# A change to a kernel

A Trainium2 kernel in raw Bass. Each change is traced through the code before it is run; then its result is given, and at the end why.

## The inputs

From the reference program:

~~~python
D_MODEL = 1024
BATCH = 1
SEQ = 1024
DEPTH = 1
N_META = 16
D_INNER = 2 * D_MODEL
D_ATTN = D_INNER // 4
D_CONV = D_INNER // 4
D_SSM = D_INNER // 2
ATTN_HEADS = 4
ATTN_QK_DIM = D_ATTN // (2 * ATTN_HEADS)
ATTN_V_DIM = 2 * ATTN_QK_DIM
SCONV_WIDTH = 3
SSM_HEAD_DIM = 64
SSM_HEADS = D_SSM // SSM_HEAD_DIM
SSM_GROUPS = 4
SSM_STATE = 128
SSM_CONV_WIDTH = 4
SSM_CONV_DIM = D_SSM + 2 * SSM_GROUPS * SSM_STATE
CHUNK = 128
N_PAD = CHUNK - N_META
NORM_EPS = 1e-5
MASK_VALUE = -1e30
IN_SPLIT_SIZES = (D_ATTN, D_ATTN, D_ATTN, D_ATTN,
                  D_CONV, D_CONV, D_CONV, D_CONV,
                  D_SSM, SSM_CONV_DIM, SSM_HEADS)
N_IN = sum(IN_SPLIT_SIZES)
IN_SPLIT_POINTS = tuple(int(s) for s in np.cumsum(IN_SPLIT_SIZES)[:-1])
kernel_name = "hybrid_diffattn_shortconv_ssd_meta"
_drawn_inputs = setup_inputs
def setup_inputs(seed: int = 0) -> dict:
    key = jax.random.key(seed)
    ks = jax.random.split(key, 16)
    nrm = jax.random.normal
    dt0 = jnp.exp(jax.random.uniform(ks[11], (DEPTH, SSM_HEADS), minval=math.log(1e-3), maxval=math.log(1e-1)))
    return {
        "x": nrm(ks[0], (BATCH, SEQ, D_MODEL), jnp.float32),
        "meta_tokens": nrm(ks[1], (N_META, D_MODEL), jnp.float32),
        "norm_w": 1.0 + 0.02 * nrm(ks[2], (DEPTH, D_MODEL), jnp.float32),
        "w_in": nrm(ks[3], (DEPTH, D_MODEL, N_IN), jnp.float32) * D_MODEL ** -0.5,
        "w_out": nrm(ks[4], (DEPTH, D_INNER, D_MODEL), jnp.float32) * D_INNER ** -0.5,
        "attn_lambda": 0.1 * nrm(ks[5], (DEPTH, 4, ATTN_QK_DIM), jnp.float32),
        "attn_norm_w": 1.0 + 0.02 * nrm(ks[6], (DEPTH, ATTN_V_DIM), jnp.float32),
        "sconv_w": nrm(ks[7], (DEPTH, SCONV_WIDTH, D_CONV), jnp.float32) * SCONV_WIDTH ** -0.5,
        "ssm_conv_w": nrm(ks[8], (DEPTH, SSM_CONV_WIDTH, SSM_CONV_DIM), jnp.float32) * SSM_CONV_WIDTH ** -0.5,
        "ssm_conv_b": 0.02 * nrm(ks[9], (DEPTH, SSM_CONV_DIM), jnp.float32),
        "ssm_a_log": jnp.log(jax.random.uniform(ks[10], (DEPTH, SSM_HEADS), minval=1.0, maxval=16.0)),
        "ssm_dt_bias": dt0 + jnp.log(-jnp.expm1(-dt0)),
        "ssm_d": 1.0 + 0.02 * nrm(ks[12], (DEPTH, SSM_HEADS), jnp.float32),
        "ssm_norm_w": 1.0 + 0.02 * nrm(ks[13], (DEPTH, D_SSM), jnp.float32),
        "final_norm_w": 1.0 + 0.02 * nrm(ks[14], (D_MODEL,), jnp.float32),
    }
def setup_inputs(seed=0):
    import zlib
    import numpy as np
    out = dict(_drawn_inputs(seed))
    spreads = {}
    factors = {'norm_w': 2.699,
     'attn_lambda': 23.9,
     'attn_norm_w': 64.0,
     'ssm_conv_b': 29.152,
     'ssm_d': 64.0,
     'ssm_norm_w': 39.976,
     'final_norm_w': 8.251}
    for name, (base, spread) in spreads.items():
        noise = np.random.default_rng([zlib.crc32(name.encode()), seed]).standard_normal(out[name].shape)
        drawn = base * np.exp(spread * noise) if base else spread * noise
        out[name] = __import__('jax').numpy.asarray(drawn.astype(out[name].dtype))
    for name, factor in factors.items():
        out[name] = (out[name] * factor).astype(out[name].dtype)
    return out
~~~

## The kernel

This version passes the check below. Parts that the changes do not touch are left out, as marked.

~~~python
import math
from contextlib import ExitStack
import numpy as np
import concourse.bass as bass
from concourse import mybir
F32 = mybir.dt.float32
F32R = mybir.dt.float32r
BF16 = mybir.dt.bfloat16
ALU = mybir.AluOpType
ACT = mybir.ActivationFunctionType
AX = mybir.AxisListType
P = 128
D = 1024
T = 1024
META = 16
L = META + T
PIECES = 3
PW = 348
LP = PIECES * PW
KD = D // P
N_IN = 7184
HEADS = 4
QK = 64
QB = T // P
CH = QB + 1
SH = 16
R = SH // HEADS
HD = 64
GW = R * HD
XB = 4
OB = 4
XT = D // P
KO = 2 * D // P
HALF = D // 2
EPS = 1e-5
LAM_INIT = 0.8 - 0.6 * math.exp(-0.3 * 0)
MASK = -1e30
O_TOP = 2.0 ** 64
C_Q, C_K, C_V, C_G, C_CB, C_CC, C_CH, C_GC = (512 * n for n in range(8))
C_Z, C_XS, C_B, C_C, C_DT = 4096, 5120, 6144, 6656, 7168
TILES = [(C_Q, P), (C_K, P), (C_V, P), (C_G, P), (C_XS, GW), (C_XS + P, GW), (C_B, P), (C_C, P),
         (C_Z, GW), (C_Z + P, GW), (C_CB, P), (C_CC, P), (C_CH, P), (C_GC, P)]
NT = len(TILES)
(TQ, TK, TV, TG, TXS0, TXS1, TB, TC, TZ0, TZ1, TCB, TCC, TCH, TGC) = range(NT)
PZ = TZ0 * PIECES
PPI = (NT - 2) * PIECES + QB
def first_piece(t):
    return t * PIECES if t <= TZ0 else PZ + QB + (t - TCB) * PIECES
def tile_of(p):
    return divmod(p, PIECES) if p < PZ else (TCB + (p - PZ - QB) // PIECES, (p - PZ - QB) % PIECES)
R_CW, R_CB, R_SW, R_SN, R_NW, R_AN, R_END = 0, 64, 80, 92, 100, 108, 109
def half_pieces(tiles, d):
    units = [[] for _ in range(len(tiles) * PIECES * 2)]
    tail = [[] for _ in range(6)]
    places = units + tail
    n = 0
    for t in tiles:
        units[n] += [("load", t + 2, d), ("split", t + 1, d)]
        if t == TXS0:
            units[n].append(("params", 0, d))
        for tc in range(PIECES):
            p = first_piece(t) + tc
            units[n].append(("project", (p, 0), d))
            units[n + 1] += [("project", (p, 1), d), ("piece", p, d)]
            n += 2
        if TXS0 <= t <= TC:
            for tap in range(4):
                places[n - 1 + tap].append(("taps", (t, tap), d))
            places[n + 3].append(("gate_taps", t, d))
        if t == TGC:
            for part in range(5):
                places[n - 1 + part].append(("conv", part, d))
    return units, tail
def ahead():
    out = [("load", 0, 1)]
    units = half_pieces([TQ, TK, TV], 1)[0]
    beside = {4: "dt", 7: "dt_cum", 9: "dt_stat", 11: "dt_row"}
    def pieces(n):
        for _ in range(n):
            at = len(done)
            if at in beside:
                out.append((beside[at], 0, 1))
            out.extend(units[at])
            done.append(at)
    done = []
    for r in range(-3, CH):
        if r == 0:
            out.append(("parameters", 0, 1))
        for name, lead in (("x_square", 3), ("x_mean", 2), ("x_power", 2), ("x_scale", 1), ("x_turn", 1), ("x_load", 1 + XB),
                           ("x_prod", 0), ("x_high", 0), ("x_low", 0)):
            if 0 <= r + lead < CH and not (name == "x_load" and r + lead < XB):
                out.append((name, r + lead, 1))
        if r == -1:
            out.append(("w_dt", 0, 1))
        if r == 1:
            out.append(("load", 1, 1))
            out.append(("lambda", 0, 1))
        if r == 2:
            out.append(("lambda_out", 0, 1))
        if r == 3:
            out.append(("split", 0, 1))
        if r == 5:
            out.append(("dt_piece", 0, 1))
            pieces(1)
        if r == 6:
            pieces(1)
        if r == 7:
            out.append(("dt_piece", 1, 1))
    out.append(("dt_piece", 2, 1))
    pieces(len(units) - len(done))
    return out
def schedule(last):
    out = []
    def add(name, arg=0, d=0):
        if not (last and d):
            out.append((name, arg, d))
    def ahead(name, t, d):
        add(name, t % NT, d + t // NT)
    def filler(units, slots):
        state = [0, 0.0]
        def fill(weight=1.0):
            state[1] += weight
            while state[0] < len(units) and state[0] < len(units) * state[1] / slots - 1e-9:
                emit(units[state[0]])
                state[0] += 1
        return fill
    def emit(unit):
        for name, arg, d in unit:
            if name in ("load", "split"):
                ahead(name, arg, d)
            else:
                add(name, arg, d)
# ... lines 133 to 219 left out
PAUSE = 4
ATT_FILL = (2, 2, 2, 2, 2, 2, 2, 2, 0)
SCAN_FILL = (1,) * 8 + (1.5, 1.5, 0)
LAST_FILL = (1,) * 9 + (0, 0)
BODY = schedule(False)
LAST = schedule(True)
AHEAD = ahead()
DVE_OWN = 82
class Chain:
    def __init__(self, sem, per):
        self.sem, self.per, self.base, self.n, self.before = sem, per, 0, 0, None
    def begin(self, i):
        if self.before is None:
            self.before = self.n
        self.base, self.n = self.before + i * self.per, 0
    def end(self):
        assert self.n == self.per, self.n
    def __call__(self, eng, ins):
        self.n += 1
        ins.then_inc(self.sem, 1)
        eng.wait_ge(self.sem, self.base + self.n)
def tiles_of(tc):
    return -(-(min((tc + 1) * PW, L) - META) // P) + 1
def token_cols(c):
    return (0, META) if c == 0 else (META + P * (c - 1), META + P * c)
def build(nc, x, meta_tokens, norm_w, w_in, w_out, attn_lambda, attn_norm_w, sconv_w, ssm_conv_w,
# ... lines 246 to 250 left out
    with ExitStack() as ctx:
        def sb(name, shape, dt=F32):
            return ctx.enter_context(nc.sbuf_tensor(name, shape, dt))
        def sem(name):
            return ctx.enter_context(nc.semaphore(name))
        u_hi = sb("u_hi", [P, KD, LP], F32R)
        u_lo = sb("u_lo", [P, KD, LP], F32R)
        w_raw = sb("w_raw", [P, 2, KD, P])
        w_hi = sb("w_hi", [P, 2, KD, P], F32R)
        w_lo = sb("w_lo", [P, 2, KD, P], F32R)
        work = sb("work", [P, 12528])
        taken = [0]
        def part(n):
            taken[0] += n
            return work[:, taken[0] - n:taken[0]]
        q_map = [part(LP), part(LP)]
        k_t = part(LP)
        v_t = part(LP)
        gate = part(LP)
        prob_flat = part(2 * L)
# ... lines 271 to 281 left out
        assert OB * T <= 4 * LP and OB * T + QB * D <= taken[0] <= 12528
        y_hi = u_hi[:, :, :].rearrange("p k n -> p (k n)")[:, 0:OB * T].rearrange("p (b n) -> p b n", b=OB)
        y_lo = u_lo[:, :, :].rearrange("p k n -> p (k n)")[:, 0:OB * T].rearrange("p (b n) -> p b n", b=OB)
        wo_raw = w_raw[:, :, :, :].rearrange("p b k n -> p (b k n)").rearrange("p (b n) -> p b n", b=OB)
        wo_hi = w_hi[:, :, :, :].rearrange("p b k n -> p (b k n)").rearrange("p (b n) -> p b n", b=OB)
# ... lines 287 to 321 left out
        rows = conv_g[:, 0:P]
        w_dt = conv_g[:, P:P + KD * SH].rearrange("p (k n) -> p k n", k=KD)
        par = sb("par", [P, R_END])
        par_cw = sb("par_cw", [P, 4, 4])
# ... lines 326 to 333 left out
        n_lam = sb("n_lam", [P, 1])
        wd_hi = sb("wd_hi", [P, KD, SH], F32R)
        wd_lo = sb("wd_lo", [P, KD, SH], F32R)
        dt_bias = conv_g[0:SH, 3 * P:3 * P + 1]
        a_bc = sb("a_bc", [P, SH])
# ... lines 339 to 344 left out
        def few(n):
            used[0] += n
            assert used[0] <= 128
            return small[:, used[0] - n:used[0]]
# ... lines 349 to 367 left out
        ps = ctx.enter_context(nc.psum_tensor("ps", [P, 8, 512], F32))
        pb = [ps[:, 0, :], ps[:, 1, :]]
        s_ps = ps[:, 2:5, :].rearrange("p b n -> p (b n)")
        t_ps = [ps[:, 5, :], ps[:, 6, :]]
        o_ps = ps[:, 7, :]
        x_ps = [ps[:, 2, :], ps[:, 3, :]]
        y_ps = [ps[:, 4, :], ps[:, 5, :]]
        st_ps = ps[:, 6, :]
        yt_ps = ps[:, 7, :]
        dt_ps = [ps[:, 4, :], ps[:, 7, :], ps[:, 4, :]]
        u_ps = [ps[:, 2:4, :].rearrange("p b n -> p (b n)"), ps[:, 5:7, :].rearrange("p b n -> p (b n)")]
        params_in = sem("params_in")
        x_in = [sem(f"x_in{b}") for b in range(XB)]
        consts = sem("consts")
        x_sq = sem("x_sq")
        x_ms = sem("x_ms")
        x_rs = sem("x_rs")
        x_n = sem("x_n")
        x_tr = sem("x_tr")
        u_prod = sem("u_prod")
        u_hi_ok = sem("u_hi_ok")
        u_lo_ok = sem("u_lo_ok")
        par_tr = sem("par_tr")
        par_ok = sem("par_ok")
        lam_sum = sem("lam_sum")
        lam_exp = sem("lam_exp")
        lam_row = sem("lam_row")
        lam_pe = sem("lam_pe")
        lam_ok = sem("lam_ok")
        dt_pe = sem("dt_pe")
        wd_hi_ok = sem("wd_hi_ok")
        wd_lo_ok = sem("wd_lo_ok")
        rows_in = sem("rows_in")
        dt_row_ok = sem("dt_row_ok")
        dt_tr = sem("dt_tr")
        dt_x = sem("dt_x")
        dt_e = sem("dt_e")
        adt_ok = sem("adt_ok")
        cum_pe = sem("cum_pe")
        acum_ok = sem("acum_ok")
        acum_tr = sem("acum_tr")
        acum_row = sem("acum_row")
        acum_st = sem("acum_st")
        stat_x = sem("stat_x")
# ... lines 412 to 460 left out
        y_gated = sem("y_gated")
# ... lines 462 to 491 left out
        def _(eng):
            def load_x(r):
                if r >= XB:
                    eng.wait_ge(x_tr, r - XB + 1)
                n = META if r == 0 else P
                src = meta_tokens if r == 0 else x_rows[(r - 1) * P:r * P, :]
                eng.dma_start(x_buf[r % XB][0:n, 0:D], src).then_inc(x_in[r % XB], 16)
            for guard in primed:
                eng.sem_inc(guard, 1)
# ... lines 501 to 520 left out
            def load_out(half, k, b):
                eng.dma_start(y_raw[:, b, :], y_dram[bass.ds(k * P, P), :]).then_inc(yw_in[b], 16)
                eng.dma_start(wo_raw[:, b, :], w_out_rows[bass.ds(k * P, P), half * HALF:(half + 1) * HALF]).then_inc(yw_in[b], 16)
            def iteration(i, steps):
                for step, a, d in steps:
                    it = i + d
                    if step == "load":
                        at, by = TILES[a]
                        eng.wait_ge(w_lo_ok, it * NT + a + 1)
                        eng.dma_start(w_raw[:, a % 2, :, :], w_in_t[:, :, bass.ds(it * by + at, P)]).then_inc(w_in_ok[a % 2], 16)
                    elif step == "x_load":
                        load_x(a)
                    elif step == "dt_row":
                        eng.wait_ge(acum_row, 1)
                        eng.dma_start(acum_dram, dt_rows).then_inc(acum_st, 16)
                    elif step == "store_attn":
                        eng.wait_ge(attn_ok, it * QB + QB + 1)
                        eng.dma_start(y_dram[bass.ds(it * P, P), :], gate[:, META:L]).then_inc(attn_st, 16)
                    elif step == "conv" and a == 4:
                        eng.wait_ge(convg_ok, it + 2)
                        eng.dma_start(y_dram[bass.ds(it * P + HEADS * P, P), :], conv_y[:, :]).then_inc(convg_st, 16)
                    elif step == "decay":
                        eng.wait_ge(seg_ok, it * QB + max(a - 2, 0) + 1)
                        eng.dma_start(acum_b[:, a % 2, :, :],
                                      acum_dram[bass.ds(it * R, R), a * P:(a + 1) * P].partition_broadcast(P)).then_inc(acum_in[a % 2], 16)
                    elif step == "store_ssm":
                        eng.wait_ge(ys_ok, it * QB + QB + 1)
                        for t in range(2):
                            eng.dma_start(y_dram[bass.ds(it * GW + (2 * HEADS + t) * P, P), :], ys[:, t, :]).then_inc(ssm_st, 16)
                    elif step == "out_load":
                        eng.wait_ge(attn_st, 16 * HEADS + 16)
                        eng.wait_ge(s_done, HEADS * 2 * QB + 1)
                        eng.wait_ge(v_tr, HEADS + 1)
                        eng.wait_ge(w_lo_ok, HEADS * NT + 2)
                        load_out(0, a, a)
# ... lines 556 to 560 left out
            def load_group(half, g):
                for b in range(OB):
                    n = half * KO + OB * g + b
                    eng.wait_ge(y_lo_ok, n - OB + 2)
                    eng.wait_ge(wo_lo_ok, n - OB + 2)
                    load_out(half, OB * g + b, b)
# ... lines 567 to 583 left out
        def _(eng):
# ... lines 585 to 598 left out
            eng.memset(m_half[:, :], -0.5).then_inc(consts, 1)
            eng.memset(u_hi[:, :, L:LP].bitcast(F32), 0.0).then_inc(consts, 1)
            eng.memset(u_lo[:, :, L:LP].bitcast(F32), 0.0).then_inc(consts, 1)
            eng.wait_ge(consts, 8)
            def power(n, to, of, rows_=P):
                return eng.tensor_tensor(to[0:rows_, n:n + 1], of[0:rows_, n:n + 1], m_half[0:rows_, :], ALU.pow)
            def low_w(n, b):
                eng.wait_ge(yw_hi, n + 1)
                eng.tensor_tensor(wo_lo[:, b, :], wo_raw[:, b, :], wo_hi[:, b, :].bitcast(F32), ALU.subtract).then_inc(wo_lo_ok, 1)
            def iteration(i, steps):
                for step, a, d in steps:
                    it = i + d
                    if step == "split":
                        eng.wait_ge(w_hi_ok, it * NT + a + 1)
                        eng.tensor_tensor(w_lo[:, a % 2, :, :], w_raw[:, a % 2, :, :],
                                          w_hi[:, a % 2, :, :].bitcast(F32), ALU.subtract).then_inc(w_lo_ok, 1)
                    elif step == "x_power":
                        eng.wait_ge(x_ms, a + 1)
                        power(a % XB, rs, ms, META if a == 0 else P).then_inc(x_rs, 1)
                    elif step == "w_dt":
                        eng.wait_ge(wd_hi_ok, 1)
                        eng.tensor_tensor(wd_lo[:, :, :], w_dt, wd_hi[:, :, :].bitcast(F32), ALU.subtract).then_inc(wd_lo_ok, 1)
                    elif step == "x_low":
                        ca, cb = token_cols(a)
                        src = (k_t, v_t)[a % 2][:, 0:KD * (cb - ca)].rearrange("p (k n) -> p k n", k=KD)
                        eng.wait_ge(u_hi_ok, a + 1)
                        eng.tensor_tensor(u_lo[:, :, ca:cb], src, u_hi[:, :, ca:cb].bitcast(F32), ALU.subtract).then_inc(u_lo_ok, 1)
                    elif step == "o_norm":
                        eng.wait_ge(o_ms_ok, it * QB + a + 2)
                        power(0, o_rs, o_ms).then_inc(o_rs_ok, 1)
                    elif step == "chunk" and a < CH - 1:
                        n = META if a == 0 else P
                        eng.wait_ge(xdt_ok, it * CH + a + 1)
                        eng.wait_ge(scan_done, it * CH + max(a - 1, 0) + 1)
                        eng.tensor_tensor(xdd[0:n, a % 2, :].rearrange("p (r d) -> p r d", r=R),
                                          xdt[0:n, a % 2, :].rearrange("p (r d) -> p r d", r=R),
                                          sg[0:n, 2, a, :].unsqueeze(2).to_broadcast([n, R, HD]), ALU.mult).then_inc(xdd_ok, 1)
                    elif step == "carry":
                        eng.wait_ge(state_ok, it * (CH - 1) + a + 1)
                        eng.tensor_tensor(state_d[:, :].rearrange("p (r d) -> p r d", r=R),
                                          state[:, :].rearrange("p (r d) -> p r d", r=R),
                                          sg[:, 4, a, :].unsqueeze(2).to_broadcast([P, R, HD]), ALU.mult).then_inc(sd_ok, 1)
                    elif step == "norm":
                        eng.wait_ge(z_ms_ok, it * QB + a + 1)
                        power(a % 2, z_rs, z_ms).then_inc(z_rs_ok, 1)
                    elif step == "out_split":
                        low_w(a, a)
            iteration(-1, AHEAD)
# ... lines 647 to 656 left out
        def _(eng):
            def high(n, b):
                eng.wait_ge(yw_in[b], (n - b) * (32 // OB) + 32)
                eng.copy(y_hi[:, b, :], y_raw[:, b, :])
                eng.copy(wo_hi[:, b, :], wo_raw[:, b, :]).then_inc(yw_hi, 1)
            def iteration(i, steps):
                for step, a, d in steps:
# ... lines 664 to 680 left out
                    elif step == "w_dt":
                        eng.wait_ge(params_in, 80)
                        eng.copy(wd_hi[:, :, :], w_dt).then_inc(wd_hi_ok, 1)
                    elif step == "x_high":
                        ca, cb = token_cols(a)
                        src = (k_t, v_t)[a % 2][:, 0:KD * (cb - ca)].rearrange("p (k n) -> p k n", k=KD)
                        eng.wait_ge(u_prod, a + 1)
                        eng.copy(u_hi[:, :, ca:cb], src).then_inc(u_hi_ok, 1)
                    elif step == "lambda":
                        eng.wait_ge(lam_sum, 1)
                        eng.activation(lam_s[:, 2:4], lam_s[:, 0:2], ACT.Exp).then_inc(lam_exp, 1)
                        eng.wait_ge(params_in, 80)
                        eng.activation(a_bc[:, :], a_bc[:, :], ACT.Exp).then_inc(lam_exp, 1)
                    elif step == "dt":
                        eng.wait_ge(dt_x, 1)
                        eng.activation(sp[:, 1, :], sp[:, 0, :], ACT.Abs).then_inc(dt_e, 1)
                        eng.wait_ge(dt_e, 1)
                        eng.activation(sp[:, 2, :], sp[:, 1, :], ACT.Exp, scale=-1.0).then_inc(dt_e, 1)
                    elif step == "dt_stat":
                        eng.wait_ge(stat_x, 1)
                        for n in (2, 3, 4):
                            ins = eng.activation(stat[:, n, :, :], stat[:, n, :, :], ACT.Exp)
                        ins.then_inc(stat_e, 1)
                    elif step == "piece":
                        t, tc = tile_of(a)
                        cols = slice(tc * PW, (tc + 1) * PW)
                        src = pb[a % 2][:, 0:PW]
                        if t not in (TK, TCH):
                            eng.wait_ge(piece_done, it * PPI + a + 2)
                        if t == TQ:
                            eng.wait_ge(s_done, it * 2 * QB + 1)
                            eng.mul(q_map[0][0:QK, cols], src[0:QK, :], QK ** -0.5)
                            eng.mul(q_map[1][QK:P, cols], src[QK:P, :], QK ** -0.5).then_inc(bank_free[a % 2], 1)
                        elif t == TV:
                            eng.wait_ge(v_tr, it + 1)
                            eng.copy(v_t[:, cols], src).then_inc(bank_free[a % 2], 1)
                        elif t == TCB:
                            eng.wait_ge(convg_ok, it + 1)
                            eng.copy(conv_b_s[:, cols], src).then_inc(bank_free[a % 2], 1)
                        elif t == TCC:
                            eng.wait_ge(convg_ok, it + 1)
                            eng.copy(conv_u[:, 2 + tc * PW:2 + (tc + 1) * PW], src).then_inc(bank_free[a % 2], 1)
                        elif t in (TG, TGC):
                            eng.activation(th_piece[:, a % 2, :], src, ACT.Tanh, scale=0.5).then_inc(th_ok, 1)
                        elif TXS0 <= t <= TC:
                            eng.wait_ge(raw_free, it * 4 + t - TXS0 + 1)
                            if t == TXS1:
                                eng.wait_ge(scan_done, it * CH + 1)
                            eng.copy(raws[(t - TXS0) % 2][:, 3 + tc * PW:3 + (tc + 1) * PW], src).then_inc(bank_free[a % 2], 1)
                    elif step == "gate_taps":
                        n = a - TXS0
# ... lines 732 to 807 left out
            def finish(t):
                eng.wait_ge(f_rs_ok, t + 1)
                eng.wait_ge(hw_ok, t + 1)
                eng.activation(h_res[:, t, 0:HALF], h_res[:, t, 0:HALF], ACT.Copy, scale=f_rs[:, t:t + 1]).then_inc(f0_ok, 1)
# ... lines 812 to 820 left out
        def _(eng):
# ... lines 822 to 829 left out
            def low_y(n, b):
                eng.wait_ge(yw_hi, n + 1)
                eng.tensor_tensor(y_lo[:, b, :], y_raw[:, b, :], y_hi[:, b, :].bitcast(F32), ALU.subtract).then_inc(y_lo_ok, 1)
            def iteration(i, steps):
                for step, a, d in steps:
                    it = i + d
                    if step == "parameters":
                        eng.wait_ge(par_tr, 1)
                        own(eng, eng.tensor_copy(par[:, :], o_ps[:, 0:R_END]))
                    elif step == "x_mean":
                        n = META if a == 0 else P
                        at = a % XB
                        eng.wait_ge(x_sq, a + 1)
                        if a >= XB:
                            eng.wait_ge(x_rs, a - XB + 1)
                        eng.tensor_scalar(ms[0:n, at:at + 1], ss[0:n, at:at + 1], 1.0 / D, EPS, ALU.mult, ALU.add).then_inc(x_ms, 1)
                    elif step == "x_scale":
                        n = META if a == 0 else P
                        at = a % XB
                        eng.wait_ge(x_rs, a + 1)
                        eng.tensor_scalar(x_buf[at][0:n, 0:D], x_buf[at][0:n, 0:D], rs[0:n, at:at + 1], None, ALU.mult).then_inc(x_n, 1)
                    elif step == "x_prod":
                        ca, cb = token_cols(a)
                        n = cb - ca
                        dst = (k_t, v_t)[a % 2][:, 0:KD * n].rearrange("p (k n) -> p k n", k=KD)
                        eng.wait_ge(x_tr, a + 1)
                        if a >= 2:
                            eng.wait_ge(u_lo_ok, a - 1)
                        eng.tensor_tensor(dst, u_ps[a % 2].rearrange("p (k n) -> p k n", k=KD)[:, :, 0:n],
                                          par[:, R_NW:R_AN].unsqueeze(2).to_broadcast([P, KD, n]), ALU.mult).then_inc(u_prod, 1)
                    elif step == "lambda":
                        own(eng, eng.tensor_scalar(a_norm[:, :], par[:, R_AN:R_END], 0.5 * (1.0 - LAM_INIT), None, ALU.mult))
                        eng.wait_ge(params_in, 80)
                        own(eng, eng.tensor_scalar(d_bc[:, :], d_bc[:, :], 0.5, None, ALU.mult))
                        own(eng, eng.tensor_tensor(lam_p[:, :, :], lam_in[:, 0:4:2, :], lam_in[:, 1:4:2, :], ALU.mult))
                        eng.tensor_reduce(lam_s[:, 0:2], lam_p[:, :, :], AX.X, ALU.add).then_inc(lam_sum, 1)
                    elif step == "lambda_out":
                        eng.wait_ge(lam_exp, 1)
                        own(eng, eng.tensor_tensor(lam_s[:, 4:5], lam_s[:, 2:3], lam_s[:, 3:4], ALU.subtract))
                        eng.tensor_scalar(lam_s[:, 5:6], lam_s[:, 4:5], LAM_INIT, -1.0, ALU.add, ALU.mult).then_inc(lam_row, 1)
                        eng.wait_ge(lam_pe, 1)
                        eng.tensor_copy(n_lam[:, :], o_ps[:, 0:1]).then_inc(lam_ok, 1)
                        eng.wait_ge(lam_ok, 1)
                    elif step == "dt_piece":
                        eng.wait_ge(dt_pe, a + 1)
                        eng.wait_ge(params_in, 80)
                        src = dt_ps[a]
                        lo = META if a == 0 else 0
                        hi = min(L - a * PW, PW)
                        at = a * PW + P - META
                        if a == 0:
                            eng.tensor_scalar(dt_rows[:, 0:META], src[0:SH, 0:META], dt_bias, None, ALU.add)
                        eng.tensor_scalar(dt_rows[:, at + lo:at + hi], src[0:SH, lo:hi], dt_bias, None, ALU.add).then_inc(dt_row_ok, 1)
                    elif step == "dt":
                        eng.wait_ge(dt_tr, 1)
                        eng.tensor_copy(sp[:, 0, :], dt_ps[0][:, 0:CH * SH]).then_inc(dt_x, 1)
# ... lines 886 to 899 left out
                        eng.scalar_tensor_tensor(sp[:, 4, :].rearrange("p (c h) -> p c h", c=CH), sp[:, 5, :].rearrange("p (c h) -> p c h", c=CH), -1.0,
                                                 a_bc[:, :].unsqueeze(1).to_broadcast([P, CH, SH]), ALU.mult, ALU.mult).then_inc(adt_ok, 1)
                    elif step == "dt_stat":
                        eng.wait_ge(cum_pe, 1)
                        eng.tensor_copy(stat[:, 1, :, :], o_ps[:, 0:CH * SH]).then_inc(acum_ok, 1)
                        eng.wait_ge(acum_ok, 1)
                        own(eng, eng.tensor_copy(stat[:, 4, :, :], o_ps[:, CH * SH:2 * CH * SH]))
                        own(eng, eng.tensor_copy(stat[:, 3, :, :], stat[:, 1, :, :]))
                        eng.tensor_tensor(stat[:, 2, :, :], stat[:, 4, :, :], stat[:, 1, :, :], ALU.subtract).then_inc(stat_x, 1)
                    elif step == "dt_row":
                        eng.wait_ge(acum_tr, 1)
                        eng.tensor_copy(dt_rows[:, 0:4 * P], ps[0:SH, 5, :])
                        eng.tensor_copy(dt_rows[:, 4 * P:8 * P], ps[0:SH, 6, :])
                        eng.tensor_copy(dt_rows[:, 8 * P:9 * P], ps[0:SH, 7, 0:P]).then_inc(acum_row, 1)
                        eng.wait_ge(stat_e, 1)
                        own(eng, eng.tensor_scalar(stat[:, 2:4, :, :], stat[:, 2:4, :, :], 0.5, None, ALU.mult))
# ... lines 916 to 932 left out
                    elif step == "piece":
                        t, tc = tile_of(a)
                        cols = slice(tc * PW, (tc + 1) * PW)
                        src = pb[a % 2][:, 0:PW]
                        done = bank_free[a % 2]
                        if t == TK:
                            eng.wait_ge(piece_done, it * PPI + a + 2)
                            eng.wait_ge(s_done, it * 2 * QB + 1)
                            eng.tensor_copy(k_t[:, cols], src).then_inc(done, 1)
                        elif t == TG:
                            eng.wait_ge(attn_st, it * 16 + 16)
                            eng.wait_ge(th_ok, it * 6 + tc + 1)
                            eng.scalar_tensor_tensor(gate[:, cols], th_piece[:, a % 2, :], 1.0, src, ALU.add, ALU.mult).then_inc(done, 1)
                        elif t == TCH:
                            eng.wait_ge(piece_done, it * PPI + a + 2)
                            eng.wait_ge(bank_free[(a - PIECES) % 2], it * (PPI // 2) + (a - PIECES) // 2 + 2)
                            c2 = slice(2 + tc * PW, 2 + (tc + 1) * PW)
                            eng.tensor_tensor(conv_u[:, c2], src, conv_u[:, c2], ALU.mult).then_inc(done, 1)
                        elif t == TGC:
                            eng.wait_ge(th_ok, it * 6 + 3 + tc + 1)
                            eng.scalar_tensor_tensor(conv_g[:, cols], th_piece[:, a % 2, :], 1.0, src, ALU.add, ALU.mult).then_inc(done, 1)
                    elif step == "taps":
                        t, j = a
                        n = t - TXS0
                        dst = (xs[:, 0, :], xs[:, 1, :], b_t, c_t)[n]
                        src = raws[n % 2]
                        if j == 0:
                            for b in range(2):
                                eng.wait_ge(bank_free[b], it * (PPI // 2) + (PIECES * (t + 1) + 1 - b) // 2 + 1)
                            own(eng, eng.tensor_scalar(dst, src[:, 0:LP], par_cw[:, 0, n:n + 1], par_cb[:, n:n + 1], ALU.mult, ALU.add))
                        else:
                            ins = eng.scalar_tensor_tensor(dst, src[:, j:j + LP], par_cw[:, j, n:n + 1], dst, ALU.mult, ALU.add)
                            if j < 3:
                                own(eng, ins)
# ... lines 967 to 1008 left out
                    elif step == "attn_out":
                        eng.wait_ge(o_tr, it * QB + a + 1)
                        ca, cb = token_cols(a + 1)
                        eng.scalar_tensor_tensor(gate[:, ca:cb], o_ps[:, 2 * P:3 * P], a_norm[:, 0:1], gate[:, ca:cb],
                                                 ALU.mult, ALU.mult).then_inc(attn_ok, 1)
                    elif step == "conv":
# ... lines 1015 to 1024 left out
                    elif step == "decay":
                        eng.wait_ge(acum_in[a % 2], it * 64 + 16 * ((a + 1) // 2))
                        eng.wait_ge(scan_done, it * CH + max(a - 1, 0) + 1)
                        for r in range(R):
                            ins = eng.tensor_scalar(lmat[:, a % 2, r, :], acum_b[:, a % 2, r, :], sg[:, 1, a, r:r + 1], 0.0,
                                                    ALU.subtract, ALU.min)
                        ins.then_inc(seg_ok, 1)
                    elif step == "chunk":
# ... lines 1033 to 1089 left out
            def add_bank(half, t):
                eng.wait_ge(out_bank, half * QB + t + 1)
                h = h_res[:, t, half * HALF:(half + 1) * HALF]
                eng.tensor_tensor(h, ps[:, t, :], h, ALU.add).then_inc(h_ok, 1)
# ... lines 1094 to 1110 left out
            def finish(t):
                eng.wait_ge(f_rs_ok, t + 1)
                eng.scalar_tensor_tensor(h_res[:, t, HALF:D], h_res[:, t, HALF:D], f_rs[:, t:t + 1], w_fin[:, HALF:D], ALU.mult, ALU.mult).then_inc(f_ok, 1)
# ... lines 1114 to 1124 left out
        def _(eng):
            def turn(dst, src, n=P):
                return eng.transpose(dst, src, ident[0:n, 0:n])
            eng.wait_ge(consts, 8)
            def project(dst, m, cols, wh, wl, ks=range(KD)):
                terms = [(wh, u_hi), (wh, u_lo), (wl, u_hi)]
                for k in ks:
                    for n, (w, u) in enumerate(terms):
                        ins = eng.matmul(dst, w[:, k, 0:m], u[:, k, cols], start=(k == 0 and n == 0), stop=(k == KD - 1 and n == 2))
                return ins
            def multiply(n, b, t, first, last):
                terms = [(y_hi, wo_hi), (y_hi, wo_lo), (y_lo, wo_hi)]
                for m, (y, w) in enumerate(terms):
                    ins = eng.matmul(ps[:, t, :], y[:, b, t * P:(t + 1) * P], w[:, b, :], start=(first and m == 0),
                                     stop=(last and m == 2), skip_group_check=True)
                return ins
            def out_tile(n, b, half, first, banks=range(QB)):
                eng.wait_ge(y_lo_ok, n + 2)
                eng.wait_ge(wo_lo_ok, n + 2)
                for t in banks:
                    if first and half == 1:
                        eng.wait_ge(h_ok, t + 1)
                    ins = multiply(n, b, t, first, False)
                if banks[-1] == QB - 1:
                    ins.then_inc(out_k, 1)
            def iteration(i, steps):
                for step, a, d in steps:
                    it = i + d
                    if step == "project":
                        p, h = a
                        t, tc = tile_of(p)
                        if (tc, h) == (0, 0):
                            eng.wait_ge(w_lo_ok, it * NT + t + 3)
                        if steps is AHEAD and h == 0:
                            eng.wait_ge(u_lo_ok, tiles_of(tc))
                        if h == 0:
                            eng.wait_ge(bank_free[p % 2], it * (PPI // 2) + p // 2 + 1)
                        ins = project(pb[p % 2][:, 0:PW], P, slice(tc * PW, (tc + 1) * PW), w_hi[:, t % 2], w_lo[:, t % 2],
                                      range(h * KD // 2, (h + 1) * KD // 2))
                        if h == 1:
                            ins.then_inc(piece_done, 1)
                    elif step == "x_turn":
                        n = META if a == 0 else P
                        eng.wait_ge(x_n, a + 1)
                        if a >= 2:
                            eng.wait_ge(u_prod, a - 1)
                        for k in range(KD):
                            ins = turn(u_ps[a % 2][:, k * P:k * P + n], x_buf[a % XB][0:n, k * P:(k + 1) * P], n)
                        ins.then_inc(x_tr, 1)
                    elif step == "dt_piece":
                        if a == 0:
                            eng.wait_ge(wd_lo_ok, 1)
                        if a == 1:
                            eng.wait_ge(lam_ok, 1)
                        if a == 2:
                            eng.wait_ge(dt_row_ok, 1)
                        eng.wait_ge(u_lo_ok, tiles_of(a))
                        project(dt_ps[a][0:SH, 0:PW], SH, slice(a * PW, (a + 1) * PW), wd_hi, wd_lo).then_inc(dt_pe, 1)
                    elif step == "dt":
                        eng.wait_ge(dt_row_ok, PIECES)
                        for c in range(CH):
                            ins = turn(dt_ps[0][:, c * SH:(c + 1) * SH], dt_rows[:, c * P:(c + 1) * P], SH)
                        ins.then_inc(dt_tr, 1)
                    elif step == "parameters":
                        eng.wait_ge(rows_in, 96)
                        turn(o_ps[:, 0:R_END], rows[0:R_END, :], R_END).then_inc(par_tr, 1)
                    elif step == "lambda_out":
                        eng.wait_ge(lam_row, 1)
                        eng.matmul(o_ps[:, 0:1], ones[0:1, :], lam_s[0:1, 5:6], start=True, stop=True).then_inc(lam_pe, 1)
                    elif step == "dt_cum":
                        eng.wait_ge(adt_ok, 1)
                        eng.wait_ge(lam_ok, 1)
                        eng.matmul(o_ps[:, 0:CH * SH], tri[:, :], sp[:, 4, :], start=True, stop=True)
                        eng.matmul(o_ps[:, CH * SH:2 * CH * SH], ones[:, :], sp[:, 4, :], start=True, stop=True).then_inc(cum_pe, 1)
                    elif step == "dt_row":
                        eng.wait_ge(acum_ok, 1)
                        eng.wait_ge(stat_x, 1)
                        for c in range(CH):
                            ins = turn(ps[0:SH, 5 + c // 4, (c % 4) * P:(c % 4 + 1) * P], stat[:, 1, c, :])
                        ins.then_inc(acum_tr, 1)
                    elif step == "turn_v":
# ... lines 1206 to 1210 left out
                        for n in range(QB):
                            turn(t_ps[n // 4][:, (n % 4) * P:(n % 4 + 1) * P], v_t[:, META + n * P:META + (n + 1) * P])
                        turn(o_ps[0:META, 0:P], v_t[:, 0:META]).then_inc(v_tr, 1)
                    elif step == "scores":
                        s, m = a
# ... lines 1216 to 1221 left out
                        eng.wait_ge(exp_ok, n + 1)
                        qa, qb = token_cols(s + 1)
                        q = q_map[m][:, qa:qb]
                        for at in range(0, (s + 1) * P, 512):
                            w = min(512, (s + 1) * P - at)
                            last = at + w == (s + 1) * P
                            eng.matmul(s_ps[:, at:at + w], q, k_t[:, META + at:META + at + w], start=True, stop=not last)
                            if last:
                                eng.matmul(s_ps[:, s * P:(s + 1) * P], ident_b[:, :], mask_b[:, :], start=False, stop=True)
                        eng.matmul(s_ps[:, (s + 1) * P:(s + 1) * P + META], q, k_t[:, 0:META], start=True, stop=True).then_inc(s_done, 1)
                    elif step == "turn":
                        eng.wait_ge(mix_ok, it * QB + a + 2)
# ... lines 1234 to 1251 left out
                    elif step == "chunk":
                        n = META if a == 0 else P
                        ca, cb = token_cols(a)
                        b = a % 2
                        if a == 0:
# ... lines 1257 to 1260 left out
                        for t in range(2):
                            turn(x_ps[b][0:n, t * P:(t + 1) * P], xs[:, t, ca:cb])
                        ins = turn(x_ps[b][0:n, 2 * P:3 * P], b_t[:, ca:cb])
                        if a > 0:
                            ins = eng.matmul(x_ps[b][:, 3 * P:4 * P], b_t[:, ca:cb], c_t[:, ca:cb], start=True, stop=True)
                        ins.then_inc(x_done, 1)
                    elif step == "z":
                        p = PZ + a - 1
                        ca, cb = token_cols(a)
                        if a == 1:
                            eng.wait_ge(w_lo_ok, it * NT + TZ1 + 2 + 1)
                        eng.wait_ge(bank_free[p % 2], it * (PPI // 2) + p // 2 + 1)
                        terms = [(u_hi, w_hi), (u_hi, w_lo), (u_lo, w_hi)]
                        for k in range(KD):
                            for n, (u, w) in enumerate(terms):
                                ins = eng.matmul(pb[p % 2][:, 0:GW], u[:, k, ca:cb], w[:, :, k, :], start=(k == 0 and n == 0), stop=(k == KD - 1 and n == 2))
                        ins.then_inc(piece_done, 1)
                    elif step == "scan":
                        n = META if a == 0 else P
                        ca, cb = token_cols(a)
                        b = a % 2
                        if a == 0:
                            eng.wait_ge(attn_ok, it * QB + QB + 1)
                        if a > 0:
                            eng.wait_ge(y_gated, it * QB + max(a - 2, 0) + 1)
                            eng.wait_ge(g_ok, it * QB + a + 1)
                            for r in range(R):
                                eng.matmul(y_ps[b][:, r * HD:(r + 1) * HD], lmat[:, b, r, :], xdt[:, b, r * HD:(r + 1) * HD], start=True, stop=True)
                            eng.wait_ge(state_ok, it * (CH - 1) + a + 1)
                            ins = eng.matmul(y_ps[b][:, GW:2 * GW], c_t[:, ca:cb], state[:, :], start=True, stop=True)
                        if a < CH - 1:
                            eng.wait_ge(xdd_ok, it * (CH - 1) + a + 2)
                            eng.wait_ge(x_free, it * CH + a + 2)
                            ins = eng.matmul(st_ps[:, 0:GW], b_n[0:n, b, :], xdd[0:n, b, :], start=True, stop=True)
                        ins.then_inc(scan_done, 1)
                    elif step == "out_begin":
                        for b in range(2):
                            eng.wait_ge(bank_free[b], HEADS * PPI // 2 + 1)
                        eng.wait_ge(x_free, HEADS * CH + 1)
                        for b in range(2):
                            out_tile(b, b, 0, b == 0, range(QB // 2))
                    elif step == "ssm_out":
                        eng.wait_ge(y_n_ok, it * QB + a)
                        eng.wait_ge(ys_ok, it * QB + a - 1 + 1)
                        turn(yt_ps[:, 0:P], y_n[:, a % 2, 0:P])
                        turn(yt_ps[:, P:2 * P], y_n[:, a % 2, P:2 * P]).then_inc(y_tr, 1)
            iteration(-1, AHEAD)
            with eng.Fori(0, HEADS - 1) as i:
                iteration(i, BODY)
            iteration(HEADS - 1, LAST)
            eng.wait_ge(y_gated, HEADS * QB + 1)
            eng.wait_ge(ys_ok, HEADS * QB + 1)
            for half in range(2):
                for b in range(OB):
                    out_tile(half * KO + b, b, half, b == 0, range(QB // 2 if half == 0 and b < 2 else 0, QB))
                with eng.Fori(1, KO // OB - 1) as g:
                    for b in range(OB):
                        out_tile(half * KO + OB * g + b, b, half, False)
                at = (half + 1) * KO - OB
                for b in range(OB - 2):
                    out_tile(at + b, b, half, False)
                eng.wait_ge(y_lo_ok, at + OB + 1)
                eng.wait_ge(wo_lo_ok, at + OB + 1)
                for t in range(QB):
                    for b in range(OB - 2, OB):
                        ins = multiply(at + b, b, t, False, b == OB - 1)
                    ins.then_inc(out_bank, 1)
_INS = ["x", "meta_tokens", "norm_w", "w_in", "w_out", "attn_lambda", "attn_norm_w", "sconv_w", "ssm_conv_w",
        "ssm_conv_b", "ssm_a_log", "ssm_dt_bias", "ssm_d", "ssm_norm_w", "final_norm_w"]
def kernel(**inputs):
# ... lines 1331 to 1334 left out
    for name in _INS:
        a = np.ascontiguousarray(inputs[name])
        arrays[f"in_{name}"] = a
        args.append(nc.dram_tensor(f"in_{name}", a.shape, mybir.dt.from_np(a.dtype), kind="ExternalInput").ap())
    args.append(nc.dram_tensor("out_0", (1, T, D), F32, kind="ExternalOutput").ap())
    args.append(nc.dram_tensor("y_scratch", (2 * D, T), F32, kind="Internal").ap())
    args.append(nc.dram_tensor("acum_scratch", (SH, CH * P), F32, kind="Internal").ap())
# ... lines 1342 to 1345 left out
~~~

## The check

Each version is built for the chip and then run in the instruction-level simulator with its race detector on. The run must end, and the outputs must be finite and agree with the reference within bounds. A version can fail by a data race, a semaphore race, a deadlock, NaN or inf, wrong values, a read of memory that it has not written, or a refusal by the build. The simulator fills memory that was never written with NaN and refuses most reads of bytes that still belong to an earlier tile.

## Change 1, to the kernel above

~~~diff
--- before.py
+++ after.py
@@ -74,7 +74,7 @@
 def ahead():
     out = [("load", 0, 1)]
     units = half_pieces([TQ, TK, TV], 1)[0]
-    beside = {4: "dt", 7: "dt_cum", 9: "dt_stat", 11: "dt_row"}
+    beside = {5: "dt", 8: "dt_cum", 10: "dt_stat", 12: "dt_row"}
     def pieces(n):
         for _ in range(n):
             at = len(done)
@@ -83,11 +83,11 @@
             out.extend(units[at])
             done.append(at)
     done = []
-    for r in range(-3, CH):
+    for r in range(-3, CH + 1):
         if r == 0:
             out.append(("parameters", 0, 1))
         for name, lead in (("x_square", 3), ("x_mean", 2), ("x_power", 2), ("x_scale", 1), ("x_turn", 1), ("x_load", 1 + XB),
-                           ("x_prod", 0), ("x_high", 0), ("x_low", 0)):
+                           ("x_low", -1), ("x_prod", 0), ("x_high", 0)):
             if 0 <= r + lead < CH and not (name == "x_load" and r + lead < XB):
                 out.append((name, r + lead, 1))
         if r == -1:
@@ -106,6 +106,7 @@
             pieces(1)
         if r == 7:
             out.append(("dt_piece", 1, 1))
+    pieces(2)
     out.append(("dt_piece", 2, 1))
     pieces(len(units) - len(done))
     return out
@@ -387,6 +388,7 @@
         u_prod = sem("u_prod")
         u_hi_ok = sem("u_hi_ok")
         u_lo_ok = sem("u_lo_ok")
+        u_lo2_ok = sem("u_lo2_ok")
         par_tr = sem("par_tr")
         par_ok = sem("par_ok")
         lam_sum = sem("lam_sum")
@@ -622,7 +624,8 @@
                         ca, cb = token_cols(a)
                         src = (k_t, v_t)[a % 2][:, 0:KD * (cb - ca)].rearrange("p (k n) -> p k n", k=KD)
                         eng.wait_ge(u_hi_ok, a + 1)
-                        eng.tensor_tensor(u_lo[:, :, ca:cb], src, u_hi[:, :, ca:cb].bitcast(F32), ALU.subtract).then_inc(u_lo_ok, 1)
+                        ks = slice(0, KD // 2)
+                        eng.tensor_tensor(u_lo[:, ks, ca:cb], src[:, ks], u_hi[:, ks, ca:cb].bitcast(F32), ALU.subtract).then_inc(u_lo_ok, 1)
                     elif step == "o_norm":
                         eng.wait_ge(o_ms_ok, it * QB + a + 2)
                         power(0, o_rs, o_ms).then_inc(o_rs_ok, 1)
@@ -855,8 +858,15 @@
                         eng.wait_ge(x_tr, a + 1)
                         if a >= 2:
                             eng.wait_ge(u_lo_ok, a - 1)
+                            eng.wait_ge(u_lo2_ok, a - 1)
                         eng.tensor_tensor(dst, u_ps[a % 2].rearrange("p (k n) -> p k n", k=KD)[:, :, 0:n],
                                           par[:, R_NW:R_AN].unsqueeze(2).to_broadcast([P, KD, n]), ALU.mult).then_inc(u_prod, 1)
+                    elif step == "x_low":
+                        ca, cb = token_cols(a)
+                        src = (k_t, v_t)[a % 2][:, 0:KD * (cb - ca)].rearrange("p (k n) -> p k n", k=KD)
+                        eng.wait_ge(u_hi_ok, a + 1)
+                        ks = slice(KD // 2, KD)
+                        eng.tensor_tensor(u_lo[:, ks, ca:cb], src[:, ks], u_hi[:, ks, ca:cb].bitcast(F32), ALU.subtract).then_inc(u_lo2_ok, 1)
                     elif step == "lambda":
                         own(eng, eng.tensor_scalar(a_norm[:, :], par[:, R_AN:R_END], 0.5 * (1.0 - LAM_INIT), None, ALU.mult))
                         eng.wait_ge(params_in, 80)
@@ -1157,6 +1167,7 @@
                             eng.wait_ge(w_lo_ok, it * NT + t + 3)
                         if steps is AHEAD and h == 0:
                             eng.wait_ge(u_lo_ok, tiles_of(tc))
+                            eng.wait_ge(u_lo2_ok, tiles_of(tc))
                         if h == 0:
                             eng.wait_ge(bank_free[p % 2], it * (PPI // 2) + p // 2 + 1)
                         ins = project(pb[p % 2][:, 0:PW], P, slice(tc * PW, (tc + 1) * PW), w_hi[:, t % 2], w_lo[:, t % 2],
@@ -1179,6 +1190,7 @@
                         if a == 2:
                             eng.wait_ge(dt_row_ok, 1)
                         eng.wait_ge(u_lo_ok, tiles_of(a))
+                        eng.wait_ge(u_lo2_ok, tiles_of(a))
                         project(dt_ps[a][0:SH, 0:PW], SH, slice(a * PW, (a + 1) * PW), wd_hi, wd_lo).then_inc(dt_pe, 1)
                     elif step == "dt":
                         eng.wait_ge(dt_row_ok, PIECES)
~~~

### Trace

1. The hunks, in order.
   - `beside` keys move from 4/7/9/11 to 5/8/10/12, so dt, dt_cum, dt_stat and dt_row each come one unit later.
   - The prologue loop gains a trip, r = 9 (CH = 9). `("x_low", -1)` moves ahead of x_prod, so x_low(a) is emitted at r = a+1.
   - `pieces(2)` goes before `("dt_piece", 2, 1)`.
   - A new semaphore `u_lo2_ok` is added.
   - GpSimd's x_low is cut to k 0..3 and keeps incrementing u_lo_ok.
   - VectorE's x_prod waits also on u_lo2_ok, and VectorE gets an x_low for k 4..7.
   - TensorE's AHEAD project and dt_piece wait on u_lo2_ok as well.

2. Do the two halves cover u_lo exactly? KD = 8, so GpSimd writes `u_lo[:, 0:4, ca:cb]` and VectorE writes 4:8. Per partition these are elements 0..4175 and 4176..8351 (LP = 1044), disjoint even as whole ranges. Columns 1040..1043 are zeroed by GpSimd's memsets, and TensorE begins with `eng.wait_ge(consts, 8)`. token_cols(0) = 0..16 and token_cols(8) = 912..1040, so everything up to L is written.

3. Is the new operand legal on VectorE? It takes fp32 staging and u_hi bitcast to F32 and writes F32R in SBUF. `low_y` does the same subtract on VectorE into F32R y_lo. All operands start at partition 0, so the Trainium skill's case of two SBUF inputs in different quadrants does not arise. `src[:, ks]` indexes two of three dimensions, as `w_hi[:, t % 2]` also indexes partially. It shares the SBUF interface with GpSimd, which costs time only.

4. Does VectorE's x_low(a) read finished data? x_prod(a) writes k_t or v_t and increments u_prod; ScalarE's x_high(a) waits `u_prod, a + 1` and increments u_hi_ok; x_low waits `u_hi_ok, a + 1`. The same chain orders VectorE's own staging write before its read, which matters because the skill says a same-engine read after write is not safe by queue order. Closed.

5. May x_prod overwrite staging too early? For a = 2, k_t is reused: it waits u_lo_ok ≥ 1 and u_lo2_ok ≥ 1, which are x_low(0) on both engines. For a = 5 both are ≥ 4, x_low(0..3), and the v_t reader was x_low(3). For a = 8 both are ≥ 7, x_low(0..6), with k_t last read by x_low(6). ScalarE's read is covered because x_low followed u_hi_ok. Each semaphore has one incrementing queue, and neither count carries a primed value in these waits, or a = 2 would not need exactly one.

6. Can the new order deadlock VectorE? At trip r its order is x_mean(r+2), x_scale(r+1), x_low(r-1), x_prod(r).
   - r = 0: x_low(-1) is excluded by `0 <= r + lead`.
   - r = 1: x_low(0) needs u_hi_ok 1, from ScalarE at r = 0 after x_prod(0). x_prod(1) needs x_tr 2, from x_turn(1) at r = 0.
   - r = 5: x_low(4) needs x_high(4), emitted at r = 4. x_prod(5) needs x_turn(5) from r = 4 and both x_low(3), emitted at r = 4.
   - r = 9: only x_low(8) remains, needing x_high(8) from r = 8.
   
   Every dependence points back to an earlier trip, or to an earlier place in the same trip.

7. GpSimd: x_low(a) now follows x_power(a+3). That needs x_mean(a+3) on VectorE, which precedes VectorE's x_low(a) at the same trip and waits on x_sq and x_rs of a tile four back. For a = 0, x_mean(3) at r = 1 depends on x_square(3) at r = 0, not on x_low(0). The body of ScalarE's x_square is left out, but it is not changed. Input loads go by x_tr, and x_turn(r+1) waits u_prod ≥ r, meaning x_prod(r-1). No cycle.

8. TensorE's waits against emission. tiles_of(0): (348-16)/128 rounds up to 3, plus 1 = 4. tiles_of(1): 680/128 up to 6, plus 1 = 7. tiles_of(2): 8 + 1 = 9.
   - dt_piece(0) at r = 5 needs x_low(3), emitted at r = 4.
   - project(0,0) at r = 5 needs the same 4.
   - dt_piece(1) at r = 7 needs x_low(6), emitted within r = 7's inner loop, ahead of the dt_piece line on both engines. VectorE's dt_piece(1) wait for dt_pe therefore comes after its own x_low(6). GpSimd has no x_power(9).
   - pieces(2) after the loop emits units 2 and 3: project(1,0), project(1,1), piece 1, needing 7.
   - dt_piece(2) needs 9, and x_low(8) came at r = 9.
   
   Without the extra trip that last wait would hang; `range(-3, CH + 1)` closes it.

9. piece 0 on ScalarE at r = 6 sits after x_high(6), and project(0,1) follows x_turn(7), which needs x_prod(5)'s... x_turn(7) waits u_prod ≥ 6, which is x_prod(5), emitted at r = 5. Consistent.

10. Do the moved dt steps break an order? Units number 18, so key 12 is emitted, and the pieces(1), pieces(1), pieces(2) calls cover units 0..3 before any key. dt_piece(2) precedes dt at unit 5. TensorE's dt waits `dt_row_ok, PIECES` before writing bank 4, which VectorE's dt_piece(2) read. dt_cum at 8 waits adt_ok from VectorE's dt at 5, with piece 3 (TK) between on VectorE needing only project(3,1) in unit 7, ahead of dt_cum. dt_stat at 10 waits cum_pe. dt_row at 12 waits acum_ok and stat_x before reusing banks 5..7. The sync queue's dt_row store precedes load 4 of unit 12, as before; nothing before VectorE's dt_row uses that load (TV's weights, load 2, came with unit 0). No reversal.

11. Does an early piece hit staging? Pieces 0 to 2 write q_map. k_t is first rewritten by piece 3 and v_t by piece 6, after project(2,0) waited for 9 on both counters on TensorE; `piece_done` then carries the order. The aliasing of dt_rows and x_buf is left out. Piece 0 already wrote q_map before dt_piece(1) and keeps its place; piece 1 only moves ahead of dt_piece(2).

12. Who else reads the second half of u_lo? BODY project and z are on TensorE, after its AHEAD waits at 9. y_lo aliases u_lo but is written at the end, long after. VectorE's x_low does not call `own`, so DVE_OWN and Chain counts are unchanged. One more semaphore: the declarations run over about 115 lines, under the 256 on the core, of which some are reserved.

13. Weighing: no fault found. The riskiest new access is x_prod overwriting k_t/v_t while VectorE's own half still reads it; `eng.wait_ge(u_lo2_ok, a - 1)` beside the u_lo_ok wait closes it. On TensorE the paired waits close u_lo. Remaining doubt lies in the unseen aliases. The forecast is that the version passes.

Verdict before the run: it passes the check (chance of passing: 90 in 100).

### Result

The version failed with a data race.

~~~text
PsumBankConflict: PSUM bank conflict (core 0): PE WRITE(ps) and the earlier DVE READ(ps) both use PSUM bank 5, partitions 0-31, and nothing orders them: the earlier instruction is DVE instruction #81 and engine PE is only synchronized with DVE instructions through #80.
Prior Instruction I-2307 : DVE TensorCopy wait:S[acum_tr]>=1 out=[dt.float32@work_set+9388:[[12528, 16], [1, 512]]] in=[dt.float32@ps_set+2560:[[4096, 16], [1, 512]]] 
Current Instruction I-4556 :  PE Matmult wait:S[y_gated]>=R[PE_tmp_4534] out=[dt.float32@ps_set+2560:[[4096, 128], [1, 128]]] in=[dt.float32@ident_set:[[128, 128], [1, 128]], dt.float32@work_set+3148:[[12528, 128], [1, 128]]] start_tensor_calc=True stop_tensor_calc=True is_transpose=True tile_size=(128, 128) tile_position=(0, 0) 
~~~

## Trying a fix

The PE write is `turn_v`'s first transpose: input `work+3148` is `v_t[:, META:]` (3 * 1044 + 16), output bank 5. DVE #81 is `dt_row`'s first copy out of `ps[0:SH, 5, :]`. In `ahead()`, piece 5, the last TK piece and VectorE's last in the prologue, lies in unit 11. Before the change `dt_row` came ahead of unit 11, so project 7's wait `bank_free[1]` >= 4 (one primed, pieces 1, 3, 5) covered its copies. Key 12 puts `dt_row` behind piece 5, likely #80, and `acum_row` is waited on by the sync queue alone. A repair must order TensorE after `dt_row`. Key 11 restores that for banks 5, 6, 7 and the later `stat` scaling; an `acum_row` wait in `turn_v` would cover only the copies. The other moved keys still precede piece 5.

~~~diff
--- before.py
+++ after.py
@@ -75,5 +75,5 @@
     out = [("load", 0, 1)]
     units = half_pieces([TQ, TK, TV], 1)[0]
-    beside = {5: "dt", 8: "dt_cum", 10: "dt_stat", 12: "dt_row"}
+    beside = {5: "dt", 8: "dt_cum", 10: "dt_stat", 11: "dt_row"}
     def pieces(n):
         for _ in range(n):
~~~

VectorE's copies of banks 5 to 7 again precede piece 5, whose `bank_free` increment project 7 awaits before `turn_v`. No count changes. `dt_stat` at 10 still precedes `dt_row` at 11; the transposes wait for `acum_ok` and `stat_x`, whose producers need only `dt_cum` at 8, so no cycle arises. The remaining risk is a later fault hidden by this one, in left-out steps or aliases; the restored order makes it small. Chance of passing: 90 in 100.

The patched version passed the check.

The pass confirms that key 11 cures the reported order; the patched version was not run on a chip. It gives up only `dt_row`'s later unit. The `turn_v` wait named in the cause is another place, untested. "one primed" rests on a left-out list, and "alone" holds of printed lines. "need only `dt_cum` at 8" is false: `dt_stat` also queues behind piece 4, which waits for project 4; still no cycle.

## Why change 1 failed

The rule is in the message: a write to a PSUM bank needs a wait that covers another engine's earlier read of that bank in the same group of 32 partitions. Before the change an increment later in VectorE's queue gave it. The Trainium skill's PSUM page says overlap on one bank and quadrant is not arbitrated and raises an error. Whether a chip would overlap is unclear: six units of projections stand between (not run).

The trace in hindsight. Step 10 went wrong. It says "dt_row at 12 waits acum_ok and stat_x before reusing banks 5..7" and ends with "No reversal". That checked only what must finish before dt_row writes its banks; the next writer after VectorE's reads was never sought. There was a reversal: dt_row and piece 5 swapped places on VectorE.

The printed lines pointed to it, though `turn_v`'s waits and its place in `BODY` are left out. `turn_v` writes `t_ps = [ps[:, 5, :], ps[:, 6, :]]`, and VectorE's `piece` branch has no TV case, so no later piece could carry the order to TensorE in the prologue.

Step 13's "Remaining doubt lies in the unseen aliases" therefore missed a printed alias. The paired u_lo waits of steps 5 and 8 do hold.

To carry over. When a step moves past another instruction on its engine, check whether that instruction's increment was the only signal covering the step's PSUM accesses, then find another engine's next access to those banks and the wait that still orders it.
